# A change to a kernel

A Trainium2 kernel in raw Bass. Each change is traced through the code before it is run; then its result is given, and at the end why.

## The inputs

From the reference program:

~~~python
D_MODEL = 1024
BATCH = 1
SEQ = 512
DEPTH = 2
CTX_LEN = 256
GRID_W = 64
EPS = 1e-6
FOURIER_GROUPS = 4
FOURIER_GD = 64
FOURIER_W = FOURIER_GROUPS * FOURIER_GD
ATT_HEADS = 8
ATT_KV_HEADS = 2
ATT_GROUP = ATT_HEADS // ATT_KV_HEADS
HEAD_DIM = 64
ATT_W = ATT_HEADS * HEAD_DIM
ATT_KV_W = ATT_KV_HEADS * HEAD_DIM
HG_HEADS = 4
HG_DK = 64
HG_DV = 64
HG_W = HG_HEADS * HG_DK
MIX_W = FOURIER_W + ATT_W + HG_W
OFF_FOURIER = 0
OFF_Q = OFF_FOURIER + FOURIER_W
OFF_K = OFF_Q + ATT_W
OFF_V = OFF_K + ATT_KV_W
OFF_FF = OFF_V + ATT_KV_W
OFF_FB = OFF_FF + HG_W
OFF_I = OFF_FB + HG_W
OFF_HQ = OFF_I + HG_W
OFF_G = OFF_HQ + HG_W
PROJ_W = OFF_G + HG_W
D_FF = -(-8 * D_MODEL // (3 * 256)) * 256
ROPE_THETA = 10000.0
Q_BLOCK = 128
HG_CHUNK = 64
N_EVEN = (DEPTH + 1) // 2
N_ODD = DEPTH // 2
D_FF_2 = 2816
NORM_EPS = 1e-6
ATTN_HEADS = 8
ATTN_WIDTH = ATTN_HEADS * HEAD_DIM
ROT_DIM = HEAD_DIM // 4
ROPE_THETA_2 = 500000.0
MOBA_BLOCK = 256
MOBA_TOPK = 3
MOBA_Q_CHUNK = 32
def setup_inputs(seed=0):
    out = dict(first_inputs(seed))
    for name, value in second_inputs(seed + 1).items():
        if name != "x":
            out[name + "_2"] = value
    return out
def setup_inputs(seed=0):
    import zlib
    import numpy as np
    out = dict(_drawn_inputs(seed))
    spreads = {}
    factors = {'q_norm': 8.0,
     'k_norm': 8.0,
     'hg_norm': 4.688,
     'lru_gate_a_b_2': 39.458,
     'lru_gate_x_b_2': 8.0}
    for name, (base, spread) in spreads.items():
        noise = np.random.default_rng([zlib.crc32(name.encode()), seed]).standard_normal(out[name].shape)
        drawn = base * np.exp(spread * noise) if base else spread * noise
        out[name] = __import__('jax').numpy.asarray(drawn.astype(out[name].dtype))
    for name, factor in factors.items():
        out[name] = (out[name] * factor).astype(out[name].dtype)
    return out
~~~

## The kernel

This version passes the check below. Parts that the changes do not touch are left out, as marked.

~~~python
from contextlib import ExitStack
import numpy as np
import concourse.bass as bass
from concourse import mybir
F32 = mybir.dt.float32
F32R = mybir.dt.float32r
U8 = mybir.dt.uint8
ALU = mybir.AluOpType
ACT = mybir.ActivationFunctionType
AX_X = mybir.AxisListType.X
P = 128
D = 1024
NC = D // P
SEQ, CTX = 512, 256
TOK = SEQ + CTX
BANK = 512
DEPTH = 2
HD = 64
DFF = 2816
GROUPS = [8, 8, 6]
PANEL = NC * 2 * P
EPS = 1e-6
MOD = 6 * NC
SH_A, SC_A, G_A, SH_F, SC_F, G_F = (NC * j for j in range(6))
UF, UQ, UK, UV, UFF, UFB, UI, UHQ, UG, UN = 0, 2, 6, 7, 8, 10, 12, 14, 16, 18
# ... lines 26 to 38 left out
COL, NCOL = column_map()
class Ticket:
    def __init__(self, sem, c, k=0, i=None):
        self.sem, self.c, self.k, self.i = sem, c, k, i
    def value(self):
        return self.i * self.k + self.c if self.k else self.c
    def at(self, step):
        return Ticket(self.sem, self.c + self.k * step)
class Carry:
    def __init__(self, book):
        self.t, self.stamp = [], None
        book.carries.append(self)
        self.book = book
    def set(self, *t):
        self.t, self.stamp = list(t), self.book.loop
    def add(self, *t):
        if self.stamp is not self.book.loop:
            self.t = []
        self.t, self.stamp = self.t + list(t), self.book.loop
# ... lines 58 to 71 stand in the diff
        final = {c: list(c.t) for c in self.carries if c.stamp is loop}
        for c, t, stamp in before:
# ... lines 74 to 86 stand in the diff
            for e in self.engines:
                e.flush()
        self.loop = None
        for c in self.carries:
            if c.stamp is loop:
# ... lines 92 to 98 stand in the diff
        self.book, self.e, self.sem, self.n, self.known, self.near = book, engine, sem, 0, {}, {}
        self.pending = []
        book.engines.append(self)
    def do(self, op, *args, inc=True, sem=None, **kw):
        if not self.book.dry:
            self.flush(op.__name__ in ("activation", "copy_predicated"))
            ins = op(*args, **kw)
            if sem is not None:
                ins.then_inc(sem, 1)
            elif inc:
                ins.then_inc(self.sem, 1)
        if sem is not None or not inc:
            return None
        self.n += 1
# ... lines 113 to 119 stand in the diff
        for t in tickets:
            if t is None:
                continue
            seen = self.near.get(t.sem) if t.k else self.known.get(t.sem)
            if t.k and (seen is None or seen[0] is not self.book.loop or seen[1] < t.c) or \
                    not t.k and (seen is None or seen < t.c):
                self.pending.append(t)
                if t.k:
                    self.near[t.sem] = (self.book.loop, t.c)
                else:
                    self.known[t.sem] = t.c
    def flush(self, fence=False):
        for t in self.pending:
            self.e.wait_ge(t.sem, t.value())
        if fence and any(t.k for t in self.pending):
            self.e.nop(nofuse=True)
        self.pending = []
    def take(self, carry):
        loop = self.book.loop
        if loop is None or carry.stamp is loop:
            self.wait(*carry.t)
        elif self.book.dry:
            loop["guards"].append((self, carry))
        elif carry in loop["final"]:
            self.wait(*[Ticket(t.sem, t.c - loop["per"][t.sem], loop["per"][t.sem], loop["i"])
                        if t.sem in loop["per"] else t for t in loop["final"][carry]])
        else:
            self.wait(*carry.t)
def ds(start, n):
    return slice(start, start + n) if isinstance(start, int) else bass.ds(start, n)
MARKS = []
def program(nc, xT, cvec, cols, panels, ada_panels, w_four, lru_gates, mats, rope1, rope2, dft_x, dft_c, masks,
# ... lines 152 to 155 left out
    with stack:
        def sb(name, shape, dt=F32, scope=stack):
            return scope.enter_context(nc.sbuf_tensor(name, shape, dt))
        def semaphore(name):
            return stack.enter_context(nc.semaphore(name))
        book = Book(nc)
        T = Engine(book, nc.tensor, semaphore("tensor_done"))
        A = Engine(book, nc.scalar, semaphore("scalar_done"))
        V = Engine(book, nc.vector, semaphore("vector_done"))
        G = Engine(book, nc.gpsimd, semaphore("gpsimd_done"))
        SP = nc.sync
# ... lines 167 to 173 stand in the diff
        WL = [sb(f"WL{s}", [P, NC, 2 * P], F32R) for s in range(2)]
        C = sb("C", [P, NCOL])
# ... lines 176 to 186 stand in the diff
        def load(eng, *pairs):
            sem = semaphore(f"load_{loads[0]}")
            loads[0] += 1
            eng.flush()
            for dst, src in pairs:
                eng.e.dma_start(dst, src).then_inc(sem, 16)
            return Ticket(sem, 16 * len(pairs))
        def col(name, j=0, n=1):
            return C[:, ds(COL[name] + j, n)]
        def everyone(*engines):
            return [Ticket(e.sem, e.n) for e in (engines or (T, A, V, G))]
        for s in range(2):
            SP.dma_start(raw[:, s, :], panels[s]).then_inc(raw_in[s], 16)
        with nc.sync.Fori(1, n_panels // 2) as i:
            for s in range(2):
                SP.wait_ge(low_done, i * 2 + (s - 1))
# ... lines 203 to 208 stand in the diff
        def split(offset=0):
            n = split_n[0] + offset
            loop = book.loop
            k, i = (1, loop["i"]) if loop else (0, None)
            s = n % 2
            A.wait(Ticket(raw_in[s], 16 * (n // 2 + 1), 16 * k, i))
            A.take(used[s])
            A.do(ac.activation, WH[s].rearrange("p k n -> p (k n)"), raw[:, s, :], ACT.Copy, sem=high_done)
# ... lines 217 to 223 stand in the diff
            k2, i = (2, loop["i"]) if loop else (0, None)
            if not last:
# ... lines 226 to 231 stand in the diff
                    T.take(bank[2 + j])
                for k in range(nk):
                    T.wait(*ready(k))
                    for q, (w, x) in enumerate(((WH, XH), (WH, XL), (WL, XH))):
                        st, sp = k == 0 and q == 0, k == nk - 1 and q == 2
                        lhsT = w[s][:, k, j * P:(j + 1) * P]
                        t = T.do(te.matmul, PS[:, j, :], lhsT, x[:, k, 0:SEQ], start=st, stop=sp, inc=sp and not ctx)
                        if ctx:
                            t = T.do(te.matmul, PS[:, 2 + j, 0:CTX], lhsT, x[:, k, SEQ:TOK], start=st, stop=sp,
                                     inc=sp)
                bank[j].set(t)
                if ctx:
                    bank[2 + j].set(t)
# ... lines 245 to 251 stand in the diff
                    panel(u, nk, rhs, ready, ctx, epilogue, first + u, False)
# ... lines 253 to 260 stand in the diff
                panel(0, nk, rhs, ready, ctx, epilogue, first + 2 * pairs + u, final and u == left - 1)
# ... lines 262 to 290 stand in the diff
            return t
        def normed(XH, XL, ctx, gain, shift, free):
# ... lines 293 to 316 left out
        def split_chunks(XH, XL, src, n, ctx, src_ready, free):
            tickets = []
            N = TOK if ctx else SEQ
# ... lines 320 to 324 left out
            for c in range(n):
                t = A.do(ac.activation, XH[:, c, 0:N], src(c)[:, 0:N], ACT.Copy)
                V.wait(t)
# ... lines 328 to 371 stand in the diff
                XL = sb(f"XL_{tag}", [P, NC, N], F32R, scope)
                HH = sb(f"HH_{tag}", [P, NC, N], F32R, scope)
# ... lines 374 to 380 stand in the diff
                for g, nk in enumerate(GROUPS):
                    mark(" gu")
                    hid = Carry(book)
                    def gate_up(c, j, t, hid=hid):
# ... lines 385 to 400 left out
                        ta = A.do(ac.activation, HH[:, ds(m, 1), :], GA[0][:, :].unsqueeze(1), ACT.Copy)
                        V.wait(ta)
                        tv = V.do(ve.tensor_tensor, HL[:, ds(m, 1), :], GA[0][:, :].unsqueeze(1),
                                  HH[:, ds(m, 1), :].bitcast(F32), ALU.subtract)
                        c_GA.set(tv)
                        hid.set(tv)
# ... lines 407 to 413 stand in the diff
                    mark(" down")
                    gemm(NC // 2, nk, (HH, HL), ready_h, ctx, lambda c, j, t, g=g: down(c, g, j, t),
                         final=final and g == len(GROUPS) - 1)
# ... lines 417 to 431 stand in the diff
                for a, b, q in spans(ctx):
                    t = V.do(ve.scalar_tensor_tensor, X[:, ds(c, 1), a:b], PS[:, ds(2 * q + j, 1), 0:b - a],
# ... lines 434 to 439 stand in the diff
            A.wait(*src_t)
            A.take(c_SQ[0])
            t = A.do(ac.activation, SQ[0][:, 0:N], src, ACT.Square)
# ... lines 443 to 454 left out
        def rope(dst, src, N, tab, direct, rotate, t_src, t_dst):
# ... lines 456 to 477 left out
            V.wait(t2)
# ... lines 479 to 486 left out
        def attend(scope, tag, dest, n_chunks, prep, tiles, K, Vt, v_half, groups, t_kv, t_mask,
                   mask):
            QR = sb(f"QR_{tag}", [P, TOK], F32, scope)
            PB = [sb(f"PB{s}_{tag}", [P, TOK], F32, scope) for s in range(2)]
            PT = [sb(f"PT{s}_{tag}", [P, TOK], F32, scope) for s in range(2)]
            OT = [sb(f"OT{s}_{tag}", [P, P], F32, scope) for s in range(2)]
# ... lines 493 to 499 stand in the diff
            for grp in range(groups):
                kv_of = (lambda c: grp) if groups > 1 else (lambda c: c)
                def body(i, grp=grp):
# ... lines 503 to 537 left out
                    def turn(x, t_exp):
# ... lines 539 to 552 left out
                        half, done = low * P, []
# ... lines 554 to 558 left out
                        V.wait(t)
                        V.take(c_PT[b])
# ... lines 561 to 566 stand in the diff
                        b, nkt = x % 2, nk // P
                        done, t_inv = turned
                        T.wait(*done)
                        T.take(bank[6])
                        for kt in range(nkt):
                            t = T.do(te.matmul, PS[:, 6, 0:P], PT[b][:, kt * P:(kt + 1) * P],
                                     Vt(kv_of(c), k0 // P + kt), start=kt == 0, stop=kt == nkt - 1,
                                     inc=kt == nkt - 1)
                        c_PT[b].set(t)
                        ob = (x // 2) % 2
                        V.wait(t, t_inv)
                        if h == 0:
                            V.take(c_OT[ob])
                        v0 = v_half(grp, h) * HD
                        t = V.do(ve.tensor_scalar, OT[ob][:, h * HD:(h + 1) * HD], PS[:, 6, v0:v0 + HD], rinv[b][:],
# ... lines 582 to 605 stand in the diff
            A.wait(*t_dst)
            for j in range(n):
# ... lines 608 to 614 left out
        def fourier(l, U, ctx, t_in):
            mark("AB")
            with ExitStack() as scope:
                AB = sb(f"AB_{l}", [P, TOK // P, 2, 2, P], F32, scope)
                WF = sb(f"WF_{l}", [P, 2, 2 * P], F32, scope)
                Z = sb(f"Z_{l}", [P, 2, SEQ], F32, scope)
                FX = sb(f"FX_{l}", [P, 2, SEQ // P, SEQ], F32, scope)
                FC = sb(f"FC_{l}", [P, 2, CTX // P, CTX], F32, scope)
                G.wait(*t_in)
                t_tab = load(G, (WF[:], w_four[l]), (FX[:], dft_x), (FC[:], dft_c))
# ... lines 625 to 631 stand in the diff
                    T.take(bank[b])
                    for fc in range(2):
# ... lines 634 to 636 left out
                    A.wait(t)
                    t_ab = A.do(ac.activation, AB[:, tt].rearrange("p a b n -> p (a b n)"), PS[:, b, :], ACT.Copy)
# ... lines 639 to 645 stand in the diff
                            t = T.do(te.matmul, PS[:, fc, 0:n], AB[:, a // P + x // 2, fc, x % 2, :],
                                     tab[:, x % 2, x // 2, :], start=x == 0, stop=x == 2 * nt - 1)
# ... lines 648 to 661 left out
        def attention1(l, U, ctx, t_in):
            mark("rope_")
            with ExitStack() as scope:
# ... lines 665 to 672 left out
                T.wait(t_tab)
                V.wait(t_tab)
# ... lines 675 to 683 left out
                N = TOK if ctx else SEQ
# ... lines 685 to 698 left out
        def hgrn(l, U, ctx, t_in):
            NT = TOK // P
            mark("cum")
            with ExitStack() as scope:
# ... lines 703 to 764 left out
                N = TOK if ctx else SEQ
# ... lines 766 to 952 left out
        def mark(name):
            if dbg is not None:
                import re
                m = re.search(r"(\d+)", str(nc.get_next_instruction_name()))
                MARKS.append((int(m[1]), name))
        def checkpoint(name):
            if dbg is not None and name in dbg:
                sem = semaphore("dbg_" + name)
                t = everyone()
                G.wait(*t)
                G.flush()
                gp.dma_start(dbg[name], X[:, :, :]).then_inc(sem, 16)
                for e in (T, A, V, G):
                    e.wait(Ticket(sem, 16))
            return stop == name
        def finish(wait):
            for e in (T, V, G):
                e.flush()
            outs = semaphore("out_landed")
            A.wait(*wait)
            A.flush()
            ac.dma_start(out, X[:, :, 0:SEQ]).then_inc(outs, 16)
            ac.wait_ge(outs, 16)
        with ExitStack() as first:
            cv = sb("cv", [P, NC, 2], F32, first)
            t = load(A, (cv[:], cvec))
            A.wait(t)
            t_cv = A.do(ac.activation, cv[:], cv[:], ACT.Silu)
# ... lines 981 to 995 stand in the diff
                    U = sb(f"U_{l}", [P, UN, TOK], F32, mixing)
                    with ExitStack() as scope:
                        XH = sb(f"XHp_{l}", [P, NC, TOK], F32R, scope)
# ... lines 999 to 1005 stand in the diff
                            def epilogue(c, j, t):
                                A.wait(t)
                                ta = A.do(ac.activation, U[:, ds(c, 1), 0:SEQ], PS[:, j:j + 1, 0:SEQ], ACT.Copy)
                                bank[j].set(ta)
                                if ctx:
                                    V.wait(t)
                                    tv = V.do(ve.tensor_copy, U[:, ds(c, 1), SEQ:TOK], PS[:, 2 + j:3 + j, 0:CTX])
# ... lines 1013 to 1019 stand in the diff
                            gemm((UN - UHQ) // 2, NC, (XH, XL), ready, False, project(False), first=UHQ // 2)
                    t = fourier(l, U, full, everyone())
                    t = attention1(l, U, full, t)
                    t = hgrn(l, U, full, t)
                    with ExitStack() as scope:
                        N = TOK if full else SEQ
# ... lines 1026 to 1074 stand in the diff
            with ExitStack() as scope:
                Y = sb(f"Y_{tag}", [P, NC, SEQ], F32, scope)
                c_Y = Carry(book)
                c_Y.set(*everyone())
                def down(c, grp, j, t):
# ... lines 1080 to 1082 left out
                    if grp == 0:
                        t = V.do(ve.tensor_copy, y, PS[:, j:j + 1, :])
# ... lines 1085 to 1093 stand in the diff
                tab = sb("rope2_t", [P, 2, SEQ], F32, scope)
                cm = sb("cm", [P, P], F32, scope)
# ... lines 1096 to 1100 left out
                t_tab = load(G, (tab[:], rope2), (cm[:], causal))
                V.wait(t_tab)
# ... lines 1103 to 1115 left out
        def lru(U, t_in):
            mark("WG")
            with ExitStack() as scope:
# ... lines 1119 to 1139 left out
                for c in range(4):
# ... lines 1141 to 1175 left out
                    V.wait(t, t2)
# ... lines 1177 to 1204 left out
        for l in range(DEPTH):
# ... lines 1206 to 1210 left out
            with ExitStack() as mixing:
                U = sb(f"U2_{l}", [P, n_in, SEQ], F32, mixing)
                with ExitStack() as scope:
                    XH = sb(f"XHq_{l}", [P, NC, SEQ], F32R, scope)
# ... lines 1215 to 1221 stand in the diff
                    t = attention2(U, everyone())
                    t = lru(U, t)
                else:
                    t = short_conv(U, everyone())
                with ExitStack() as scope:
# ... lines 1227 to 1234 stand in the diff
            ffn2(f"b{l}", 3 * l + 2, final=l == DEPTH - 1)
            if checkpoint(f"b{l}2"):
# ... lines 1237 to 1239 left out
def rotation(pairs, heads=2, source=None):
    m = np.zeros((P, P), np.float32)
    for h in range(heads):
        base = (source if source is not None else h) * HD
        for first, w in pairs:
# ... lines 1245 to 1307 left out
    both = np.concatenate([gate.reshape(D, DFF // P, P), up.reshape(D, DFF // P, P)], 2).reshape(D, 2 * DFF)
    both = column_panels(both)
    out, at = [], 0
    for nk in GROUPS:
# ... lines 1312 to 1337 left out
    ada = np.concatenate([column_panels(a["w_ada"][l]) for l in range(DEPTH)], 0)
# ... lines 1339 to 1358 left out
~~~

## The check

Each version is built for the chip and then run in the instruction-level simulator with its race detector on. The run must end, and the outputs must be finite and agree with the reference within bounds. A version can fail by a data race, a semaphore race, a deadlock, NaN or inf, wrong values, a read of memory that it has not written, or a refusal by the build. The simulator fills memory that was never written with NaN and refuses most reads of bytes that still belong to an earlier tile. The race detector takes semaphore waits and drains, with what follows from them, as order. Queue order serves between TensorE's matmuls and transposes, except in the row-tile case below; on another engine it does not order a compute instruction's write after an earlier compute instruction's read, whatever the distance. It also counts as data races, when nothing orders them, two engines on one PSUM bank and 32-partition quadrant, reads included; two matmuls from different row tiles of one tiling mode into one bank and quadrant; and two Pool instructions in which different Q7 cores both read or both write the same 16 partitions, the cores being counted from each operand's start partition. A wait on an engine's compute instruction covers its earlier compute instructions. Most reads of SBUF or PSUM bytes last written under another tensor's name are refused, padding included.

## Change 1, to the kernel above

~~~diff
--- before.py
+++ after.py
@@ -58,14 +58,18 @@
 class Book:
     def __init__(self, nc):
         self.nc, self.engines, self.carries, self.loop, self.dry = nc, [], [], None, False
-    def repeat(self, steps, body):
+    def repeat(self, steps, body, peel=False):
         if steps == 1:
             body(0)
             return
+        first = 0
+        if peel:
+            body(0)
+            first = 1
         before = [(c, list(c.t), c.stamp) for c in self.carries]
         base = {e: e.n for e in self.engines}
         known = {e: dict(e.known) for e in self.engines}
-        self.loop, self.dry = {"guards": [], "final": {}, "per": {}, "i": None}, True
+        self.loop, self.dry = {"guards": [], "final": {}, "per": {}, "i": None, "first": first}, True
         loop = self.loop
         body(0)
         per = {e.sem: e.n - base[e] for e in self.engines}
@@ -74,13 +78,15 @@
             c.t, c.stamp = t, stamp
         for e in self.engines:
             e.n, e.known = base[e], known[e]
+        for c, t in final.items():
+            final[c] = [Ticket(x.sem, x.c - per[x.sem] * first) if x.sem in per else x for x in t]
         self.loop, self.dry = None, False
         for engine, carry in loop["guards"]:
             if carry in final:
                 engine.wait(*carry.t)
         for e in self.engines:
             e.flush()
-        with self.nc.Fori(0, steps) as i:
+        with self.nc.Fori(first, steps) as i:
             loop.update(per=per, final=final, i=i)
             self.loop = loop
             body(i)
@@ -92,7 +98,7 @@
                 c.t, c.stamp = [t.at(steps - 1) for t in c.t], None
         for e in self.engines:
             assert e.n == base[e] + per[e.sem]
-            e.n = base[e] + steps * per[e.sem]
+            e.n = base[e] + (steps - first) * per[e.sem]
             e.near = {}
 class Engine:
     def __init__(self, book, engine, sem):
@@ -113,7 +119,8 @@
         loop = self.book.loop
         if loop is None:
             return Ticket(self.sem, self.n)
-        return Ticket(self.sem, self.n, loop["per"].get(self.sem, 0), loop["i"])
+        per = loop["per"].get(self.sem, 0)
+        return Ticket(self.sem, self.n - per * loop["first"], per, loop["i"])
     def wait(self, *tickets):
         if self.book.dry:
             return
@@ -167,7 +174,7 @@
         te, ac, ve, gp = nc.tensor, nc.scalar, nc.vector, nc.gpsimd
         raw_in = [semaphore(f"panel_landed_{s}") for s in range(2)]
         high_done, low_done = semaphore("panel_high"), semaphore("panel_low")
-        ada_in = [semaphore(f"ada_landed_{s}") for s in range(2)]
+        ada_in = [semaphore(f"ada_landed_{s}") for s in range(8)]
         X = sb("X", [P, NC, TOK])
         raw = sb("raw", [P, 2, PANEL])
         WH = [sb(f"WH{s}", [P, NC, 2 * P], F32R) for s in range(2)]
@@ -176,11 +183,14 @@
         M = sb("M", [P, mats.shape[1], P])
         mod = sb("mod", [P, DEPTH, MOD, 2])
         SQ = [sb(f"SQ{s}", [P, TOK]) for s in range(2)]
+        SS = sb("SS", [P, TOK])
         RS = sb("RS", [P, TOK])
+        eps = sb("eps", [P, 1])
+        one = sb("one", [P, 1])
         HM = sb("HM", [P, 2])
         PS = stack.enter_context(nc.psum_tensor("PS", [P, 8, BANK], F32))
         bank = [Carry(book) for _ in range(8)]
-        c_SQ, c_RS, c_X, c_XN = [Carry(book), Carry(book)], Carry(book), Carry(book), Carry(book)
+        c_SQ, c_RS, c_SS, c_X = [Carry(book), Carry(book)], Carry(book), Carry(book), Carry(book)
         ONES, EYE, BO, RQ, D0, D1, R0, R1, R2, DC, DS = (M[:, j, :] for j in range(11))
         stack.enter_context(nc.Block())
         loads = [0]
@@ -203,6 +213,8 @@
                 SP.dma_start(raw[:, s, :], panels[bass.ds(i * 2 + s, 1)].rearrange("a p n -> p (a n)"))\
                     .then_inc(raw_in[s], 16)
         t_const = load(G, (C[:], cols), (M[:], mats), (HM[:], head_mask))
+        t_eps = V.do(ve.memset, eps[:], EPS)
+        t_one = V.do(ve.memset, one[:], 1.0)
         t_cv_x = load(A, (X[:, :, :], xT))
         split_n = [0]
         used = [Carry(book), Carry(book)]
@@ -217,7 +229,7 @@
             V.wait(Ticket(high_done, n + 1, 2 * k, i))
             V.do(ve.tensor_tensor, WL[s].rearrange("p k n -> p (k n)"), raw[:, s, :],
                  WH[s].bitcast(F32).rearrange("p k n -> p (k n)"), ALU.subtract, sem=low_done)
-        def panel(n_local, nk, rhs, ready, ctx, epilogue, p, last):
+        def panel(n_local, nk, rhs, ready, ctx, epilogue, p, last, beside=None):
             n = split_n[0] + n_local
             s = n % 2
             loop = book.loop
@@ -226,6 +238,8 @@
                 split(n_local + 1)
             XH, XL = rhs
             for j in range(2):
+                if beside:
+                    beside(j)
                 T.wait(Ticket(low_done, n + 1, k2, i))
                 T.take(bank[j])
                 if ctx:
@@ -245,7 +259,7 @@
                 if j == 1:
                     used[s].set(t)
                 epilogue(p * 2 + j, j, t)
-        def gemm(n, nk, rhs, ready, ctx, epilogue, final=False, first=0):
+        def gemm(n, nk, rhs, ready, ctx, epilogue, final=False, first=0, beside=None):
             pairs = n // 2 - (1 if final else 0)
             if pairs == 1:
                 for u in range(2):
@@ -253,8 +267,11 @@
             elif pairs > 1:
                 def body(i):
                     for u in range(2):
-                        panel(u, nk, rhs, ready, ctx, epilogue, i * 2 + (first + u), False)
-                book.repeat(pairs, body)
+                        panel(u, nk, rhs, ready, ctx, epilogue, i * 2 + (first + u), False,
+                              (lambda j: beside(i, 2 * u + j)) if beside else None)
+                    if beside:
+                        beside(i, 4)
+                book.repeat(pairs, body, pairs > 2)
             split_n[0] += 2 * pairs
             left = n - 2 * pairs
             for u in range(left):
@@ -262,29 +279,41 @@
                 split_n[0] += 1
         def spans(ctx):
             return [(0, SEQ, 0), (SEQ, TOK, 1)] if ctx else [(0, SEQ, 0)]
-        def mean_square(src, n, ctx):
+        def squares_begin(ctx):
+            V.take(c_SS)
+            c_SS.set(V.do(ve.memset, SS[:, 0:TOK if ctx else SEQ], 0.0))
+        def squares(src, u, ctx, *ready):
             N = TOK if ctx else SEQ
+            A.wait(*ready)
+            A.take(c_SQ[u])
+            t = A.do(ac.activation, SQ[u][:, 0:N].unsqueeze(1), src, ACT.Square)
+            V.wait(t)
+            V.take(c_SS)
+            t2 = V.do(ve.tensor_tensor, SS[:, 0:N], SS[:, 0:N], SQ[u][:, 0:N], ALU.add)
+            c_SQ[u].set(t2)
+            c_SS.set(t2)
+            return t
+        def squares_end(ctx):
+            T.take(c_SS)
             T.take(bank[6])
             T.take(bank[7])
+            for a, b, q in spans(ctx):
+                t = T.do(te.matmul, PS[:, 6 + q, 0:b - a], ONES, SS[:, a:b], start=True, stop=True)
+            c_SS.set(t)
+            inverse_root(6, TOK if ctx else SEQ, t)
+        def mean_square(src, n, ctx):
+            squares_begin(ctx)
+            N = TOK if ctx else SEQ
             for c in range(n):
-                u = c % 2
-                A.take(c_SQ[u])
-                A.take(c_X)
-                t = A.do(ac.activation, SQ[u][:, 0:N], src(c)[:, 0:N], ACT.Square)
-                T.wait(t)
-                for a, b, q in spans(ctx):
-                    t = T.do(te.matmul, PS[:, 6 + q, 0:b - a], ONES, SQ[u][:, a:b], start=c == 0, stop=c == n - 1)
-                c_SQ[u].set(t)
-            inverse_root(6, N, t)
+                squares(src(c)[:, 0:N].unsqueeze(1), c % 2, ctx)
+            squares_end(ctx)
         def inverse_root(b, N, t):
-            V.wait(t)
-            V.take(c_RS)
+            A.wait(t, t_eps)
+            A.take(c_RS)
             flat = PS[:, b:b + 2, :].rearrange("p b n -> p (b n)")
-            t = V.do(ve.tensor_scalar, RS[:, 0:N], flat[:, 0:N], EPS, None, ALU.add)
+            t = A.do(ac.activation, RS[:, 0:N], flat[:, 0:N], ACT.Sqrt, bias=eps[:])
             bank[b].set(t)
             bank[b + 1].set(t)
-            A.wait(t)
-            t = A.do(ac.activation, RS[:, 0:N], RS[:, 0:N], ACT.Sqrt)
             V.wait(t)
             t = V.do(ve.reciprocal, RS[:, 0:N], RS[:, 0:N])
             c_RS.set(t)
@@ -328,44 +357,80 @@
                 tickets.append(V.do(ve.tensor_tensor, XL[:, c, 0:N], src(c)[:, 0:N],
                                     XH[:, c, 0:N].bitcast(F32), ALU.subtract))
             return lambda k: [tickets[k]]
-        def modulation(l, cv, t_cv):
-            scope = ExitStack()
-            ada_raw = sb(f"ada_raw_{l}", [P, 2, NC, 2 * P], F32, scope)
-            A.wait(*everyone())
-            def body(i):
-                for s in range(2):
-                    loop = book.loop
-                    k, it = (16, loop["i"]) if loop else (0, None)
-                    A.take(c_ada[s])
-                    if not book.dry:
-                        A.flush()
-                        ac.dma_start(ada_raw[:, s, :, :].rearrange("p k n -> p (k n)"),
-                                     ada_panels[bass.ds(i * 2 + (l * MOD // 2 + s), 1)]
-                                     .rearrange("a p n -> p (a n)")).then_inc(ada_in[s], 16)
-                    T.wait(Ticket(ada_in[s], 16 * (l * MOD // 4 + 1), k, it))
-                    T.wait(t_cv)
-                    T.take(bank[4 + s])
-                    for j in range(2):
-                        for k_ in range(NC):
-                            t = T.do(te.matmul, PS[:, 4 + s, j * 2:j * 2 + 2], ada_raw[:, s, k_, j * P:(j + 1) * P],
-                                     cv[:, k_, :], start=k_ == 0, stop=k_ == NC - 1, inc=k_ == NC - 1 and j == 1)
-                    c_ada[s].set(t)
-                    V.wait(t)
-                    V.wait(t_const)
-                    bias = C[:, ds(i * 4 + (COL["b_ada"] + l * MOD + 2 * s), 2)].unsqueeze(2).broadcast_to([P, 2, 2])
-                    t = V.do(ve.tensor_tensor, mod[:, l, ds(i * 4 + 2 * s, 2), :],
-                             PS[:, 4 + s, 0:4].rearrange("p (a b) -> p a b", a=2), bias, ALU.add)
-                    bank[4 + s].set(t)
-            book.repeat(MOD // 4, body)
-            t = Ticket(V.sem, V.n)
-            V.wait(t)
-            for sc in (SC_A, SC_F):
-                t = V.do(ve.tensor_scalar, mod[:, l, sc:sc + NC, :], mod[:, l, sc:sc + NC, :], 1.0, None, ALU.add)
+        def modulation_buffers(tag, n, scope):
+            ring = sb(f"ada_{tag}", [P, n, NC, 2 * P], F32, scope)
+            AD[:] = [sb(f"AD{s}_{tag}", [P, 2, 2 * P], F32, scope) for s in range(2)]
+            for s in range(2):
+                c_ada[s].set(*everyone())
+                c_AD[s].set(*everyone())
+            return ring
+        def modulation_fetch(ring, slot, n):
+            G.take(c_ada[slot])
+            if not book.dry:
+                G.flush()
+                gp.dma_start(ring[:, slot].rearrange("p k n -> p (k n)"),
+                             ada_panels[ds(n, 1)].rearrange("a p n -> p (a n)")).then_inc(ada_in[slot], 16)
+        def modulation_terms(ring, slot, landed, both=True):
+            s = slot % 2
+            V.wait(landed, t_cv)
+            V.take(c_AD[s])
+            t = None
+            for k in range(NC):
+                V.wait(t)
+                for q in range(2 if both else 1):
+                    if k == 0:
+                        t = V.do(ve.tensor_scalar, AD[s][:, q, :], ring[:, slot, 0, :], cv[:, 0, q:q + 1], None,
+                                 ALU.mult)
+                    else:
+                        t = V.do(ve.scalar_tensor_tensor, AD[s][:, q, :], ring[:, slot, k, :], cv[:, k, q:q + 1],
+                                 AD[s][:, q, :], ALU.mult, ALU.add)
+            c_ada[slot].set(t)
+            c_AD[s].set(t)
+            return t
+        def modulation_sum(slot, l, p, terms, both=True):
+            s = slot % 2
+            b = 4 + s
+            T.wait(terms, t_one)
+            T.take(bank[b])
+            for j in range(2):
+                for q in range(2 if both else 1):
+                    t = T.do(te.matmul, PS[:, b, 2 * j + q:2 * j + q + 1], AD[s][:, q, j * P:(j + 1) * P], one[:],
+                             start=True, stop=True, inc=j == 1 and q == both)
+            c_AD[s].set(t)
+            V.wait(t, t_const)
+            n = 2 if both else 1
+            bias = C[:, ds(p * 2 + (COL["b_ada"] + l * MOD), 2)].unsqueeze(2).broadcast_to([P, 2, n])
+            t = V.do(ve.tensor_tensor, mod[:, l, ds(p * 2, 2), 0:n],
+                     PS[:, b, 0:4].rearrange("p (a b) -> p a b", a=2)[:, :, 0:n], bias, ALU.add)
+            bank[b].set(t)
+        def one_plus(l, sc):
+            t = V.do(ve.tensor_scalar, mod[:, l, sc:sc + NC, :], mod[:, l, sc:sc + NC, :], 1.0, None, ALU.add)
             A.wait(t)
             V.wait(t)
-            scope.close()
-        c_ada = [Carry(book), Carry(book)]
-        def ffn(tag, ctx, gain, shift, down, final=False):
+        def modulation_beside(ring, l, first, rounds, pairs, both=True):
+            n0 = ada_count[0]
+            ada_count[0] += rounds * pairs
+            plan = {1: ("F0 F1", "V0", "V1 S0", "", "S1"), 2: ("F0 F1", "V0 F2", "V1 S0 F3", "S1 V2 V3", "S2 S3")}
+            terms = {}
+            def beside(i, x):
+                loop = book.loop
+                for what in plan[rounds][x].split():
+                    m = int(what[1])
+                    p = i * (2 * rounds) + (first + m)
+                    if what[0] == "F":
+                        modulation_fetch(ring, m % 2, p + l * (MOD // 2))
+                    elif what[0] == "V":
+                        k, it = (16 * rounds, loop["i"]) if loop else (0, None)
+                        landed = 16 * (n0 + m // 2 + 1 + (0 if loop else i * rounds))
+                        terms[m] = modulation_terms(ring, m % 2, Ticket(ada_in[m % 2], landed, k, it), both)
+                    else:
+                        modulation_sum(m % 2, l, p, terms[m], both)
+            return beside
+        c_ada = [Carry(book) for _ in range(8)]
+        c_AD = [Carry(book) for _ in range(2)]
+        AD = []
+        ada_count = [0]
+        def ffn(tag, ctx, gain, shift, down, begin, final=False, ada=None):
             N = TOK if ctx else SEQ
             with ExitStack() as scope:
                 XH = sb(f"XH_{tag}", [P, NC, N], F32R, scope)
@@ -374,7 +439,8 @@
                 HL = sb(f"HL_{tag}", [P, NC, N], F32R, scope)
                 GA = [sb(f"GA{s}_{tag}", [P, N], F32, scope) for s in range(1)]
                 mark("ffn " + tag)
-                mean_square(lambda c: X[:, c, :], NC, ctx)
+                squares_end(ctx)
+                begin()
                 mark(" normed")
                 ready = normed(XH, XL, ctx, gain, shift, everyone())
                 c_GA, c_hid = Carry(book), Carry(book)
@@ -407,7 +473,7 @@
                     def c_of(c):
                         return half[0]
                     half = [0]
-                    panel_epilogue(nk, (XH, XL), ready, ctx, gate_up, half)
+                    panel_epilogue(nk, (XH, XL), ready, ctx, gate_up, half, ada(scope, g) if ada else None)
                     t_hid = hid.t
                     def ready_h(k, nk=nk, t_hid=t_hid):
                         return t_hid if k == nk - 1 else [Ticket(V.sem, t_hid[0].c - per_chunk(ctx))]
@@ -417,15 +483,18 @@
                 return everyone()
         def per_chunk(ctx):
             return 3 if ctx else 2
-        def panel_epilogue(nk, rhs, ready, ctx, gate_up, half):
+        def panel_epilogue(nk, rhs, ready, ctx, gate_up, half, beside):
             pairs = nk // 2
             def body(i):
                 for u in range(2):
                     half[0] = i * 2 + u
-                    panel(u, NC, rhs, ready, ctx, gate_up, 0, False)
-            book.repeat(pairs, body)
+                    panel(u, NC, rhs, ready, ctx, gate_up, 0, False,
+                          (lambda j: beside(i, 2 * u + j)) if beside else None)
+                if beside:
+                    beside(i, 4)
+            book.repeat(pairs, body, True)
             split_n[0] += nk
-        def add_to_x(l, g_col, ctx):
+        def add_to_x(l, g_col, ctx, sum_group, sum_ctx):
             def down(c, g, j, t):
                 V.wait(t)
                 V.take(c_X)
@@ -434,6 +503,8 @@
                              mod[:, l, ds(c + g_col, 1), q:q + 1].rearrange("p a b -> p (a b)"),
                              X[:, ds(c, 1), a:b], ALU.mult, ALU.add)
                     bank[2 * q + j].set(t)
+                if g == sum_group:
+                    t = squares(X[:, ds(c, 1), 0:TOK if sum_ctx else SEQ], j, sum_ctx, t)
                 c_X.set(t)
             return down
         def head_norm(dst, src, N, gain, src_t):
@@ -493,7 +564,7 @@
             nmax = [sb(f"nmax{s}_{tag}", [P, 1], F32, scope) for s in range(2)]
             rsum = [sb(f"rsum{s}_{tag}", [P, 1], F32, scope) for s in range(2)]
             rinv = [sb(f"rinv{s}_{tag}", [P, 1], F32, scope) for s in range(2)]
-            c_QR, c_U = Carry(book), Carry(book)
+            c_QR = Carry(book)
             c_PB, c_PT, c_OT = ([Carry(book), Carry(book)] for _ in range(3))
             c_nm, c_rs = ([Carry(book), Carry(book)] for _ in range(2))
             steps = [(q0, k0, nk, dm, h) for q0, k0, nk, dm in tiles for h in range(2)]
@@ -561,6 +632,7 @@
                         done.append(V.do(ve.tensor_copy, PT[b][:, half:nk], PS[:, 5, 0:nk - half]))
                         bank[5].set(done[-1])
                         V.wait(t_exp)
+                        V.take(c_rs[b])
                         return done, V.do(ve.reciprocal, rinv[b][:], rsum[b][:])
                     def values(x, turned):
                         q0, k0, nk, dm, h = steps[x]
@@ -582,24 +654,26 @@
                                  None, ALU.mult)
                         c_rs[b].set(t)
                         bank[6].set(t)
-                        if h == 1:
-                            T.wait(t)
-                            T.take(bank[7])
-                            t = T.do(te.transpose, PS[:, 7, 0:P], OT[ob][:, :], EYE)
-                            c_OT[ob].set(t)
-                            A.wait(t)
-                            t = A.do(ac.activation, dest(c, q0), PS[:, 7, 0:P].unsqueeze(1), ACT.Copy)
-                            bank[7].set(t)
-                            c_U.set(t)
+                        return (ob, q0, t) if h == 1 else None
+                    def turn_back(ob, q0, t):
+                        T.wait(t)
+                        T.take(bank[7])
+                        t = T.do(te.transpose, PS[:, 7, 0:P], OT[ob][:, :], EYE)
+                        c_OT[ob].set(t)
+                        A.wait(t)
+                        t = A.do(ac.activation, dest(c, q0), PS[:, 7, 0:P].unsqueeze(1), ACT.Copy)
+                        bank[7].set(t)
                     n = len(steps)
-                    exps, turns = {}, {}
+                    exps, turns, back = {}, {}, None
                     for x in range(-2, n):
                         if x + 2 < n:
                             exps[x + 2] = scores(x + 2)
                         if 0 <= x + 1 < n:
                             turns[x + 1] = turn(x + 1, exps[x + 1])
-                        if x >= 0:
-                            values(x, turns[x])
+                        if back:
+                            turn_back(*back)
+                        back = values(x, turns[x]) if x >= 0 else None
+                    turn_back(*back)
                 book.repeat(n_chunks // groups, body)
         def token_major(dst, src, n, t_src, t_dst):
             T.wait(*t_src)
@@ -625,7 +699,6 @@
                 T.wait(*t_in)
                 A.wait(*t_in)
                 V.wait(*t_in)
-                T.wait(t_tab)
                 t_ab = None
                 for tt in range((TOK if ctx else SEQ) // P):
                     b = 4 + tt % 2
@@ -639,7 +712,7 @@
                     bank[b].set(t_ab)
                 for a, n, tab in ((0, SEQ, FX), (SEQ, CTX, FC))[:2 if ctx else 1]:
                     nt = n // P
-                    T.wait(t_ab)
+                    T.wait(t_ab, t_tab)
                     for fc in range(2):
                         T.take(bank[fc])
                         for x in range(2 * nt):
@@ -981,15 +1054,34 @@
             A.wait(t_cv_x, t_const)
             V.wait(t_cv_x, t_const)
             T.wait(t_const)
-            mean_square(lambda c: X[:, c, :], NC, True)
             mark("mod0")
-            modulation(0, cv, t_cv)
+            with ExitStack() as scope:
+                ring = modulation_buffers("start", 8, scope)
+                for s in range(8):
+                    modulation_fetch(ring, s, s)
+                mean_square(lambda c: X[:, c, :], NC, True)
+                terms = {}
+                for s in range(9):
+                    if s < 8:
+                        terms[s] = modulation_terms(ring, s, Ticket(ada_in[s], 16))
+                    if s:
+                        modulation_sum(s - 1, 0, s - 1, terms[s - 1])
+                V.wait(Ticket(V.sem, V.n))
+                one_plus(0, SC_A)
+                ada_count[0] = 1
+            def ada_in_ffn(scope, g):
+                if g == 0:
+                    ada_ring.append(modulation_buffers("ffn", 2, scope))
+                    return modulation_beside(ada_ring[0], 1, 0, 1, 4)
+                return modulation_beside(ada_ring[0], 1, 8, 2, 4, False) if g == 1 else None
+            ada_ring = []
             split(0)
             for l in range(DEPTH):
                 full = l < DEPTH - 1
                 if l:
-                    mark("mod1")
-                    modulation(l, cv, t_cv)
+                    V.wait(Ticket(V.sem, V.n))
+                    one_plus(l, SC_A)
+                    one_plus(l, SC_F)
                 def gain_of(j, l=l):
                     return lambda c, q: mod[:, l, j + c, q:q + 1]
                 with ExitStack() as mixing:
@@ -999,7 +1091,7 @@
                         XL = sb(f"XLp_{l}", [P, NC, TOK], F32R, scope)
                         free = everyone()
                         if l:
-                            mean_square(lambda c: X[:, c, :], NC, True)
+                            squares_end(True)
                         ready = normed(XH, XL, True, gain_of(SC_A), gain_of(SH_A), free)
                         mark("win")
                         def project(ctx):
@@ -1013,7 +1105,10 @@
                                     bank[2 + j].set(tv)
                             return epilogue
                         if full:
-                            gemm(UN // 2, NC, (XH, XL), ready, True, project(True))
+                            ring = modulation_buffers("win", 2, scope)
+                            gemm(UN // 2, NC, (XH, XL), ready, True, project(True),
+                                 beside=modulation_beside(ring, 0, 8, 2, 4))
+                            one_plus(0, SC_F)
                         else:
                             gemm(UK // 2, NC, (XH, XL), ready, False, project(False))
                             gemm((UHQ - UK) // 2, NC, (XH, XL), ready, True, project(True), first=UK // 2)
@@ -1026,49 +1121,70 @@
                         XH = sb(f"XHo_{l}", [P, NC, N], F32R, scope)
                         XL = sb(f"XLo_{l}", [P, NC, N], F32R, scope)
                         ready = split_chunks(XH, XL, lambda c: U[:, c, :], NC, full, t, t)
-                        add = add_to_x(l, G_A, full)
+                        add = add_to_x(l, G_A, full, 0, full)
+                        squares_begin(full)
                         gemm(NC // 2, NC, (XH, XL), ready, full, lambda c, j, t: add(c, 0, j, t))
                 if checkpoint(f"mix{l}"):
                     finish(everyone())
                     return
-                ffn(f"f{l}", full, gain_of(SC_F), gain_of(SH_F), add_to_x(l, G_F, full))
+                ffn(f"f{l}", full, gain_of(SC_F), gain_of(SH_F),
+                    add_to_x(l, G_F, full, len(GROUPS) - 1, full), lambda full=full: squares_begin(full),
+                    ada=ada_in_ffn if l == 0 else None)
                 if checkpoint(f"ffn{l}"):
                     finish(everyone())
                     return
-            mean_square(lambda c: X[:, c, :], NC, False)
+            squares_end(False)
+            squares_begin(False)
             V.take(c_RS)
             V.take(c_X)
             for c in range(NC):
                 t = V.do(ve.scalar_tensor_tensor, X[:, c, 0:SEQ], X[:, c, 0:SEQ], col("final", c), RS[:, 0:SEQ],
                          ALU.mult, ALU.mult)
+                t_sq = squares(X[:, c:c + 1, 0:SEQ], c % 2, False, t)
             c_RS.add(t)
-            c_X.set(t)
-        def post_norm(src, g, half, ready):
+            c_X.set(t, t_sq)
+        YS = [sb(f"YS{s}", [P, SEQ]) for s in range(2)]
+        c_YS = [Carry(book), Carry(book)]
+        for y in c_YS:
+            y.set(*everyone())
+        def post_norm(src, g, half, ready, more):
             mark("post")
             A.wait(*ready)
             V.wait(*ready)
-            mean_square(src, NC, False)
-            V.take(c_RS)
+            squares_end(False)
+            if more:
+                squares_begin(False)
             t = V.do(ve.tensor_scalar, col("post", g * NC, NC), col("post", g * NC, NC), 0.5 if half else 1.0, None,
                      ALU.mult)
             V.wait(t)
             V.take(c_X)
+            V.take(c_RS)
+            t_sq = None
+            t = scaled(0, src, g)
             for c in range(NC):
-                u = c % 2
-                V.take(c_SQ[u])
-                t = V.do(ve.scalar_tensor_tensor, SQ[u][:, 0:SEQ], src(c)[:, 0:SEQ], col("post", g * NC + c),
-                         RS[:, 0:SEQ], ALU.mult, ALU.mult)
+                t_next = scaled(c + 1, src, g) if c + 1 < NC else None
                 V.wait(t)
-                t = V.do(ve.tensor_tensor, X[:, c, 0:SEQ], X[:, c, 0:SEQ], SQ[u][:, 0:SEQ], ALU.add)
-                c_SQ[u].set(t)
-            c_RS.add(t)
-            c_X.set(t)
+                t = V.do(ve.tensor_tensor, X[:, c, 0:SEQ], X[:, c, 0:SEQ], YS[c % 2][:], ALU.add)
+                c_YS[c % 2].set(t)
+                if more:
+                    t_sq = squares(X[:, c:c + 1, 0:SEQ], c % 2, False, t)
+                t_x, t = t, t_next
+            c_RS.add(t_x)
+            c_X.set(t_x, t_sq)
+            out_ready.append(t_x)
+        def scaled(c, src, g):
+            V.take(c_YS[c % 2])
+            return V.do(ve.scalar_tensor_tensor, YS[c % 2][:], src(c)[:, 0:SEQ], col("post", g * NC + c),
+                        RS[:, 0:SEQ], ALU.mult, ALU.mult)
+        out_ready = []
         def pre_gain(g):
             return lambda c, q: col("pre", g * NC + c)
-        def store(dst, evict=True):
+        def store(dst, summed=False):
             def epilogue(c, j, t):
                 A.wait(t)
                 ta = A.do(ac.activation, dst(c), PS[:, j:j + 1, :], ACT.Copy)
+                if summed:
+                    ta = squares(PS[:, j:j + 1, :], j, False, t)
                 bank[j].set(ta)
             return epilogue
         def ffn2(tag, g, final=False):
@@ -1085,9 +1201,11 @@
                     else:
                         t = V.do(ve.tensor_tensor, y, PS[:, j:j + 1, :], y, ALU.add)
                     bank[j].set(t)
+                    if grp == len(GROUPS) - 1:
+                        squares(y, j, False, t)
                     c_Y.set(t)
-                ffn(tag, False, pre_gain(g), None, down, final)
-                post_norm(lambda c: Y[:, c, :], g, True, c_Y.t)
+                ffn(tag, False, pre_gain(g), None, down, lambda: squares_begin(False), final)
+                post_norm(lambda c: Y[:, c, :], g, True, c_Y.t, not final)
         def attention2(U, t_in):
             mark("rope2_t")
             with ExitStack() as scope:
@@ -1215,7 +1333,7 @@
                     XL = sb(f"XLq_{l}", [P, NC, SEQ], F32R, scope)
                     free = everyone()
                     mark("win")
-                    mean_square(lambda c: X[:, c, :], NC, False)
+                    squares_end(False)
                     ready = normed(XH, XL, False, pre_gain(3 * l + 1), None, free)
                     gemm(n_in // 2, NC, (XH, XL), ready, False, store(lambda c: U[:, ds(c, 1), :]))
                 if l == 0:
@@ -1227,8 +1345,9 @@
                     XH = sb(f"XHr_{l}", [P, NC, SEQ], F32R, scope)
                     XL = sb(f"XLr_{l}", [P, NC, SEQ], F32R, scope)
                     ready = split_chunks(XH, XL, lambda c: U[:, c, :], NC, False, t, t)
-                    gemm(NC // 2, NC, (XH, XL), ready, False, store(lambda c: U[:, ds(c + 8, 1), :]))
-                    post_norm(lambda c: U[:, 8 + c, :], 3 * l + 1, False, everyone())
+                    squares_begin(False)
+                    gemm(NC // 2, NC, (XH, XL), ready, False, store(lambda c: U[:, ds(c + 8, 1), :], True))
+                    post_norm(lambda c: U[:, 8 + c, :], 3 * l + 1, False, everyone(), True)
             if checkpoint(f"b{l}1"):
                 finish(everyone())
                 return
~~~

### Trace

1. Hunks in order.
 - `Book.repeat`: peeled first trip, `Fori(first, steps)`, tickets rebased by `per * first`.
 - Semaphores: `ada_in` grows from 2 to 8.
 - Persistent SBUF: new `SS` [P,768], `eps`, `one`; new carry `c_SS`.
 - `panel`, `gemm`, `panel_epilogue`: a `beside` callback.
 - `squares_begin/squares/squares_end` replace the body of `mean_square`; `inverse_root` takes EPS as Sqrt bias (banks 6, 7).
 - Modulation: DMA on the Pool queue into a ring, eight weighted sums on VectorE into `AD`, then matmuls with `one` in banks 4, 5.
 - `ffn`, `add_to_x`: square sums taken in the epilogues.
 - `attend`: transpose delayed by one step; `c_U` dropped.
 - `fourier`: the table wait moves to the second product.
 - Main: start ring of 8, "win" ring of 2, "ffn" ring of 2; `one_plus` for the scales.
 - Second half: `YS`, `scaled`, `post_norm`, `store(summed)`.

2. Peel arithmetic. Question: are tickets right at `i=1`? Take base n=B after the peeled trip and `per`=p. A looped instruction at offset q gets c = B+q-p, k=p, so at i=1 its value is B+q, which is the actual count. At the end, `t.at(steps - 1)` gives B+q+p(steps-2), and `e.n` becomes B+p(steps-1). A carried wait takes `t.c - per` from a `final` already lowered by p; at i=1 it yields B+q-p, the peeled trip's own instruction. Consistent. With `nk`=6 the `Fori(1, 3)` runs twice, also consistent.

3. Panel semaphores. `split_n[0]` stays fixed through the peel, so `low_done` is waited at n+1 for trip 0 and n+1+2i later, giving n+3 at i=1. `raw_in` follows with 16 per trip per slot. Closed.

4. `ada_in` counts. Start: each of 8 slots gets 16, waited at 16. Then `ada_count[0] = 1`. Win: rounds 2, pairs 4. Slot 0 at i=0, m=0 waits 16*(1+0+1)=32, after fetch 2 of that slot; m=2 waits 48. At i=1, m=0 waits 32+32=64, its fourth fetch; at i=3, m=2 waits 48+96=144, its ninth. `ada_count` is then 9. FFN g=0 starts at 16*10=160, the tenth. After four trips it is 13, and g=1 starts at 224. Each fetch follows `G.take(c_ada[slot])`, so only one DMA per slot is outstanding. Closed.

5. `ready_h` uses `t_hid[0].c - per_chunk(ctx)`. Question: do the added VectorE instructions break the offset? They only lie between the last two chunks, so the previous chunk's subtraction lies further back than 3; the wait at n-3 is later than needed, never earlier. Closed by the in-order count.

6. VectorE hazards in `modulation_terms`: `V.wait(t)` precedes each k, and t is the last q's instruction, so both accumulators are complete. The Trainium skill's VectorE page says the per-op DRAIN does not make a same-engine read after write safe and that a semaphore does; the wait is there. `one_plus(0, SC_F)` after the win `gemm` has no wait of its own, but its columns 32 to 39 come from p=16 to 19, trip i=2, and the terms of trip 3 have since waited on later VectorE instructions. Closed.

7. Does every read of `mod` find written bytes? In the first FFN, g=1 uses `modulation_beside(ada_ring[0], 1, 8, 2, 4, False)`. The last argument is `both=False`, so n=1 and the write is `mod[:, l, ds(p * 2, 2), 0:n]`, column q=0 only. There p runs over i*4+8+m = 8..23, so columns 16..47 of layer 1 get q=0 only. SC_F = 8*4 = 32. Then at l=1 `one_plus(l, SC_F)` reads `mod[:, l, sc:sc+NC, :]`, both q, so `mod[:, 1, 32:40, 1]` is read with no printed write. The old `modulation` wrote both. That is a read of never written memory, though layer 1's FFN needs only q=0. It is met in simulation, after the build.

8. SBUF space in "win", in bytes per partition. Persistent:
 - X 8*768*4 = 24576
 - raw 2*2048*4 = 16384
 - WH 2*8192 = 16384, WL 16384: running 73728
 - M at least 11*512 = 5632: 79360
 - mod 2*48*2*4 = 768: 80128
 - SQ 2*3072 = 6144: 86272
 - RS 3072, SS 3072: 92416
 - HM 8, eps 4, one 4, cv 64: 92496
 - C: NCOL*4; `column_map` is left out, but it holds at least b_ada's 96 columns, 384 bytes: 92880

 Live scopes in win: U 18*768*4 = 55296 gives 148176; XH and XL 2*24576 = 49152 give 197328. These remain open when `modulation_buffers("win", 2, scope)` runs. Its ring is 2*8*256*4 = 16384, giving 213712, and `AD` is 2*(2*256*4) = 4096, giving 217808.

9. The limit: the Trainium skill's SBUF page gives 224 KiB active per partition less 16 KiB of DMA descriptor scratch, about 208 KiB = 212992. The total is at least 4816 over, before the rest of C. The old win held 217808-20480-3072-8 = 194248 plus the same rest, so it fitted. Do any of these tensors die earlier? `cv` lives in `first`, U in `mixing`, XH and XL in the same `scope` as the ring; none closes before the `gemm`. The start ring of 65536 sits in its own closed scope.

10. The same sum in the first FFN: 92880 + XH, XL, HH, HL 4*24576 = 98304 gives 191184; GA 3072 gives 194256; ring and AD 20480 give 214736, again at least 1744 over. A second place fails by the same rule, later in program order.

11. Remaining places. `inverse_root` reads PSUM from ScalarE after the matmul ticket and sets both banks. `store(summed=True)` frees the bank with the Square's ticket, after the Copy on the same engine. `turn_back` waits on the `values` ticket, and `c_OT` is set before the next h=0 write of that slot. `fourier` waits `t_tab` before FX; `WF` users stand in left-out lines. `YS` alternates with `c_YS`. No earlier fault shows there.

12. Weighing. Two faults stand. The win allocation exceeds the usable SBUF on any schedule and is met while the kernel is built. The unwritten `mod[:, 1, 32:40, 1]` would be met only if the build succeeded. The forecast is a refusal for lack of space; the residual doubt is the exact size of the builder's reserve, and with a smaller reserve the unwritten read is next.

Verdict before the run: the build refuses it (chance of passing: 4 in 100).

### Result

The version read memory that it had not written, or went out of bounds.

~~~text
RuntimeError: Attempt to read data for sbuf tensor mod (id: 14) accessed memory that's partially uninitialized
~~~

## Trying a fix

Step 7 found it: the message's partially uninitialized `mod` is `mod[:, 1, 32:40, :]` in `one_plus(l, SC_F)`, whose q=1 half has no writer. A repair must narrow that read and write to q=0, which keeps the saving intended by `both=False`.

~~~diff
--- before.py
+++ after.py
@@ -404,6 +404,6 @@
                      PS[:, b, 0:4].rearrange("p (a b) -> p a b", a=2)[:, :, 0:n], bias, ALU.add)
             bank[b].set(t)
-        def one_plus(l, sc):
-            t = V.do(ve.tensor_scalar, mod[:, l, sc:sc + NC, :], mod[:, l, sc:sc + NC, :], 1.0, None, ALU.add)
+        def one_plus(l, sc, n=2):
+            t = V.do(ve.tensor_scalar, mod[:, l, sc:sc + NC, 0:n], mod[:, l, sc:sc + NC, 0:n], 1.0, None, ALU.add)
             A.wait(t)
             V.wait(t)
@@ -1082,5 +1082,5 @@
                     V.wait(Ticket(V.sem, V.n))
                     one_plus(l, SC_A)
-                    one_plus(l, SC_F)
+                    one_plus(l, SC_F, 1)
                 def gain_of(j, l=l):
                     return lambda c, q: mod[:, l, j + c, q:q + 1]
~~~

The narrowed operation reads only the eight q=0 elements that group 1 of the first FFN wrote, and layer 1's FFN and its `add_to_x` use q=0 alone. `one_plus(l, SC_A)` keeps both halves, which group 0 wrote. No buffer or semaphore count changes. The risk is a fault hidden behind this read: layer 1, `post_norm` and the `YS` alternation may run for the first time here. Their printed waits look complete, so a pass is more likely than not. Chance of passing: 77 in 100.

The patched version passed the check.

The lines that differ remove only the q=1 half of this read and write, and the patched run met no other unwritten read; the patched version was not run on a chip. "A repair must narrow" is too strong: dropping `False` from group 1's `modulation_beside` call would write both halves, though it would give up the saving. The patch keeps `both=False`.

## Why change 1 failed

The rule is the check's own: it refuses most reads of bytes that nothing has written, this `one_plus` included, even for a result that nobody uses. Before the change `modulation` wrote both q of every column, so whole-slice updates were safe. The unwritten values would not reach the outputs. The operation is elementwise, so q = 1 cannot alter q = 0, and layer 1's epilogue takes q from `spans(False)`, which is 0. `normed`, which takes the `SC_F` gain, stands in left-out lines; the patched version leaves the q = 1 half of those columns unwritten and passed, so nothing in that run read it.

On a chip. Only the checker objects to this; by the code and the pages no harm to the result on a chip follows (not run).

The trace in hindsight. Step 7 found the fault and its columns correctly; step 12 ranked it second. Step 9 went wrong. It took "about 208 KiB = 212992" as the builder's limit and set 217808 against it. The additions in steps 8 and 10 recount correctly, as lower bounds, at 217808 and 214736, but the first run got past the build and the patched version passed with the same allocations. So this build accepted allocations above 212992. That figure, from the Trainium skill's SBUF page, and this result disagree about the reserve. Both totals lie below the same page's 224 KiB, or 229376 bytes.

No printed line of the kernel sets the 16 KiB aside. Step 9 turned a page's approximate usable size into a certain refusal, and step 12 put it first "on any schedule", while itself doubting the reserve. Step 10's conclusion that the first FFN "fails by the same rule" is false for the same reason. The unwritten read needed no such assumption: `0:n` in the write and `:` in the read are both printed. Step 5's "only" is also false: `beside` puts VectorE instructions between earlier chunks and after the last one too. Its conclusion stands, because `t_hid` is the last chunk's own ticket.

To carry over. When a change narrows which elements a producer writes, as `both=False` does here, compare the write's slice with every later read that may cover the dropped elements, including in-place updates whose extra results nobody uses. A space total between the page's approximate usable size and the active SBUF size does not make a refusal certain where no printed line shows the reserve.
